# Router shift bias: per-partition product and sum on VectorE, then one ones-matmul, in place of sixteen broadcast matmuls

A Trainium2 kernel in raw Bass, reviewed for correctness before it was run.

## The reference

~~~python
import math
import numpy as np
import jax
import jax.numpy as jnp
from jax import lax
D_MODEL = 2048
BATCH = 1
SEQ = 256
DEPTH = 1
GRID_W = 64
N_MIXERS = 3
NORM_EPS = 1e-6
NEG_INF = -1e30
DA_HEADS = 8
DA_HEAD_DIM = 128
DA_WIDTH = DA_HEADS * 2 * DA_HEAD_DIM
DA_Q_BLOCK = 128
GLA_HEADS = 4
GLA_KEY_DIM = D_MODEL // 2
GLA_VAL_DIM = D_MODEL
GLA_DK = GLA_KEY_DIM // GLA_HEADS
GLA_DV = GLA_VAL_DIM // GLA_HEADS
GLA_GATE_RANK = 16
GLA_TAU = 16.0
GLA_CHUNK = 64
NA_HEADS = 64
NA_HEAD_DIM = 32
NA_WIDTH = NA_HEADS * NA_HEAD_DIM
NA_ROWS = 8
NA_COLS = 16
MOE_GROUPS = 4
MOE_EXPERTS_PER_GROUP = 8
MOE_EXPERTS = MOE_GROUPS * MOE_EXPERTS_PER_GROUP
MOE_TOP_K = 2
MOE_D_FF = 512
MOE_BLOCK = 128
kernel_name = "hybrid_diffattn_gla_natten_hmoe_encoder"
def rms_norm(x, g):
    xf = x.astype(jnp.float32)
    y = xf * lax.rsqrt(jnp.mean(xf * xf, axis=-1, keepdims=True) + NORM_EPS)
    return (y * g.astype(jnp.float32)).astype(x.dtype)
def lambda_init(layer_idx):
    return 0.8 - 0.6 * math.exp(-0.3 * layer_idx)
def alibi_slopes(n_heads):
    return jnp.asarray(2.0 ** (-8.0 * np.arange(1, n_heads + 1) / n_heads), dtype=jnp.float32)
def diff_attention(h, w_in, w_out, lam_q1, lam_k1, lam_q2, lam_k2, subln_g, lam_init):
    bsz, t, _ = h.shape
    f32 = jnp.float32
    q, k, v = jnp.split(h @ w_in, 3, axis=-1)
    q = q.reshape(bsz, t, DA_HEADS, 2, DA_HEAD_DIM) * DA_HEAD_DIM ** -0.5
    k = k.reshape(bsz, t, DA_HEADS, 2, DA_HEAD_DIM)
    v = v.reshape(bsz, t, DA_HEADS, 2 * DA_HEAD_DIM)
    lam = (jnp.exp(jnp.sum(lam_q1.astype(f32) * lam_k1.astype(f32)))
           - jnp.exp(jnp.sum(lam_q2.astype(f32) * lam_k2.astype(f32))) + lam_init)
    slopes = alibi_slopes(DA_HEADS)
    n_blk = t // DA_Q_BLOCK
    q_blocks = q.reshape(bsz, n_blk, DA_Q_BLOCK, DA_HEADS, 2, DA_HEAD_DIM).transpose(1, 0, 3, 4, 2, 5)
    k_t = k.transpose(0, 2, 3, 1, 4)
    v_t = v.transpose(0, 2, 1, 3)
    key_pos = jnp.arange(t)
    def block(args):
        q_blk, start = args
        s = jnp.einsum('bhiqd,bhikd->bhiqk', q_blk, k_t).astype(f32)
        q_pos = start + jnp.arange(DA_Q_BLOCK)
        dist = jnp.abs(q_pos[:, None] - key_pos[None, :]).astype(f32)
        p = jax.nn.softmax(s - slopes[None, :, None, None, None] * dist, axis=-1)
        a = p[:, :, 0] - lam * p[:, :, 1]
        return jnp.einsum('bhqk,bhkv->bhqv', a.astype(v_t.dtype), v_t)
    o = lax.map(block, (q_blocks, jnp.arange(n_blk, dtype=jnp.int32) * DA_Q_BLOCK))
    o = o.transpose(1, 0, 3, 2, 4).reshape(bsz, t, DA_HEADS, 2 * DA_HEAD_DIM)
    o = rms_norm(o, subln_g) * (1.0 - lam_init)
    return o.reshape(bsz, t, DA_WIDTH) @ w_out
def _gla_chunked(q, k, v, log_a):
    bsz, nh, t, dk = q.shape
    dv = v.shape[-1]
    cs = GLA_CHUNK
    n = t // cs
    q = q.reshape(bsz, nh, n, cs, dk)
    k = k.reshape(bsz, nh, n, cs, dk)
    v = v.reshape(bsz, nh, n, cs, dv)
    b = jnp.cumsum(log_a.reshape(bsz, nh, n, cs, dk), axis=3)
    b_end = b[:, :, :, -1:, :]
    q_in = q * jnp.exp(b)
    k_in = k * jnp.exp(-b)
    k_out = k * jnp.exp(b_end - b)
    lower = jnp.tril(jnp.ones((cs, cs), dtype=bool))
    att = jnp.where(lower, jnp.einsum('bhncd,bhnsd->bhncs', q_in, k_in), 0.0)
    o_intra = jnp.einsum('bhncs,bhnsv->bhncv', att, v)
    def step(state, xs):
        q_c, k_c, v_c, dec_c = xs
        o_c = jnp.einsum('bhcd,bhdv->bhcv', q_c, state)
        state = dec_c[..., None] * state + jnp.einsum('bhcd,bhcv->bhdv', k_c, v_c)
        return state, o_c
    xs = (jnp.moveaxis(q_in, 2, 0), jnp.moveaxis(k_out, 2, 0), jnp.moveaxis(v, 2, 0),
          jnp.moveaxis(jnp.exp(b_end[:, :, :, 0, :]), 2, 0))
    state0 = jnp.zeros((bsz, nh, dk, dv), jnp.float32)
    _, o_inter = lax.scan(step, state0, xs)
    return (o_intra + jnp.moveaxis(o_inter, 0, 2)).reshape(bsz, nh, t, dv)
def gla_mixer(h, w_in, gate_w2_f, gate_b_f, gate_w2_b, gate_b_b, norm_g, w_out):
    bsz, t, _ = h.shape
    f32 = jnp.float32
    cuts = [GLA_KEY_DIM, 2 * GLA_KEY_DIM, 2 * GLA_KEY_DIM + GLA_VAL_DIM, 2 * GLA_KEY_DIM + 2 * GLA_VAL_DIM]
    q, k, v, r, g_lr = jnp.split(h @ w_in, cuts, axis=-1)
    g_f, g_b = jnp.split(g_lr, 2, axis=-1)
    log_a_f = jax.nn.log_sigmoid((g_f @ gate_w2_f + gate_b_f).astype(f32)) / GLA_TAU
    log_a_b = jax.nn.log_sigmoid((g_b @ gate_w2_b + gate_b_b).astype(f32)) / GLA_TAU
    def heads(z, dh):
        return z.astype(f32).reshape(bsz, t, GLA_HEADS, dh).transpose(0, 2, 1, 3)
    qh = heads(q, GLA_DK) * GLA_DK ** -0.5
    kh = heads(k, GLA_DK)
    vh = heads(v, GLA_DV)
    o_fwd = _gla_chunked(qh, kh, vh, heads(log_a_f, GLA_DK))
    flip = lambda z: jnp.flip(z, axis=2)
    o_bwd = flip(_gla_chunked(flip(qh), flip(kh), flip(vh), flip(heads(log_a_b, GLA_DK))))
    o = (o_fwd + o_bwd).transpose(0, 2, 1, 3)
    o = rms_norm(o, norm_g) * jax.nn.silu(r.astype(f32)).reshape(bsz, t, GLA_HEADS, GLA_DV)
    return o.reshape(bsz, t, GLA_VAL_DIM).astype(h.dtype) @ w_out
def neighborhood_attention(h, w_in, rpb, w_out):
    bsz, t, _ = h.shape
    rows = t // GRID_W
    kr = min(NA_ROWS, rows)
    q, k, v = jnp.split(h @ w_in, 3, axis=-1)
    shape5 = (bsz, rows, GRID_W, NA_HEADS, NA_HEAD_DIM)
    q = q.reshape(shape5) * NA_HEAD_DIM ** -0.5
    k = k.reshape(shape5)
    v = v.reshape(shape5)
    col = np.arange(GRID_W)
    col_start = np.clip(col - NA_COLS // 2, 0, GRID_W - NA_COLS)
    in_window = (col[None, :] >= col_start[:, None]) & (col[None, :] < col_start[:, None] + NA_COLS)
    col_off = np.clip(col[None, :] - col[:, None] + NA_COLS - 1, 0, 2 * NA_COLS - 2)
    def row_block(r):
        r0 = jnp.clip(r - kr // 2, 0, rows - kr)
        k_band = lax.dynamic_slice_in_dim(k, r0, kr, axis=1)
        v_band = lax.dynamic_slice_in_dim(v, r0, kr, axis=1)
        q_row = lax.dynamic_index_in_dim(q, r, axis=1, keepdims=False)
        s = jnp.einsum('bqhd,bikhd->bhqik', q_row, k_band).astype(jnp.float32)
        row_off = r0 + jnp.arange(kr) - r + NA_ROWS - 1
        bias = rpb[:, row_off][:, :, col_off].transpose(0, 2, 1, 3)
        s = jnp.where(in_window[None, None, :, None, :], s + bias[None].astype(jnp.float32), NEG_INF)
        p = jax.nn.softmax(s.reshape(bsz, NA_HEADS, GRID_W, kr * GRID_W), axis=-1).reshape(s.shape)
        return jnp.einsum('bhqik,bikhd->bqhd', p.astype(v_band.dtype), v_band)
    o = lax.map(row_block, jnp.arange(rows, dtype=jnp.int32))
    o = o.transpose(1, 0, 2, 3, 4).reshape(bsz, t, NA_WIDTH)
    return o @ w_out
def _experts_sorted(hf, expert_id, weight, w_gu, w_d):
    n_tok, d = hf.shape
    n_exp = w_gu.shape[0]
    flat_e = expert_id.reshape(-1)
    n_asg = flat_e.shape[0]
    order = jnp.argsort(flat_e)
    sorted_e = flat_e[order]
    tok = order // MOE_TOP_K
    counts = jnp.bincount(flat_e, length=n_exp)
    start = jnp.cumsum(counts) - counts
    padded = (counts + MOE_BLOCK - 1) // MOE_BLOCK * MOE_BLOCK
    pad_end = jnp.cumsum(padded)
    pad_start = pad_end - padded
    slot = pad_start[sorted_e] + jnp.arange(n_asg) - start[sorted_e]
    n_blocks = -(-n_asg // MOE_BLOCK) + n_exp
    buf = jnp.zeros((n_blocks * MOE_BLOCK, d), hf.dtype).at[slot].set(hf[tok])
    block_e = jnp.minimum(jnp.searchsorted(pad_end, jnp.arange(n_blocks) * MOE_BLOCK, side='right'), n_exp - 1)
    def block(args):
        xb, e = args
        g, u = jnp.split(xb @ w_gu[e], 2, axis=-1)
        return (jax.nn.silu(g) * u) @ w_d[e]
    out = lax.map(block, (buf.reshape(n_blocks, MOE_BLOCK, d), block_e)).reshape(-1, d)
    contrib = out[slot] * weight.reshape(-1)[order][:, None].astype(out.dtype)
    return jnp.zeros((n_tok, d), out.dtype).at[tok].add(contrib)
def hierarchical_moe(h, rg_w, rg_b, re_w, re_b, w_gu, w_d):
    bsz, t, d = h.shape
    f32 = jnp.float32
    hf = h.reshape(-1, d)
    n_tok = hf.shape[0]
    g_prob = jax.nn.softmax((hf @ rg_w).astype(f32) + rg_b.astype(f32), axis=-1)
    g_p, g_idx = lax.top_k(g_prob, 1)
    e_logits = ((hf @ re_w).astype(f32) + re_b.astype(f32)).reshape(n_tok, MOE_GROUPS, MOE_EXPERTS_PER_GROUP)
    e_logits = e_logits[jnp.arange(n_tok), g_idx[:, 0]]
    e_p, e_idx = lax.top_k(jax.nn.softmax(e_logits, axis=-1), MOE_TOP_K)
    e_p = e_p / jnp.sum(e_p, axis=-1, keepdims=True)
    weight = g_p * e_p
    expert_id = g_idx * MOE_EXPERTS_PER_GROUP + e_idx
    return _experts_sorted(hf, expert_id, weight, w_gu, w_d).reshape(bsz, t, d)
def setup_inputs(seed: int = 0) -> dict:
    key = jax.random.key(seed)
    keys = jax.random.split(key, 40)
    D = D_MODEL
    n_da = len(range(0, DEPTH, N_MIXERS))
    n_gla = len(range(1, DEPTH, N_MIXERS))
    n_na = len(range(2, DEPTH, N_MIXERS))
    def nrm(i, shape, scale):
        return jax.random.normal(keys[i], shape, jnp.float32) * scale
    def gain(i, shape):
        return 1.0 + nrm(i, shape, 0.05)
    gla_in_cols = 2 * GLA_KEY_DIM + 2 * GLA_VAL_DIM + 2 * GLA_GATE_RANK
    return {
        "x": nrm(0, (BATCH, SEQ, D), 1.0),
        "c": nrm(1, (BATCH, D), 1.0),
        "ada_w": nrm(2, (DEPTH, D, 6 * D), 0.5 * D ** -0.5),
        "ada_b": nrm(3, (DEPTH, 6 * D), 0.02),
        "norm1_g": gain(4, (DEPTH, D)),
        "norm2_g": gain(5, (DEPTH, D)),
        "router_g_w": nrm(6, (DEPTH, D, MOE_GROUPS), D ** -0.5),
        "router_g_b": nrm(7, (DEPTH, MOE_GROUPS), 0.01),
        "router_e_w": nrm(8, (DEPTH, D, MOE_EXPERTS), D ** -0.5),
        "router_e_b": nrm(9, (DEPTH, MOE_EXPERTS), 0.01),
        "moe_w_gu": nrm(10, (DEPTH, MOE_EXPERTS, D, 2 * MOE_D_FF), D ** -0.5),
        "moe_w_d": nrm(11, (DEPTH, MOE_EXPERTS, MOE_D_FF, D), MOE_D_FF ** -0.5),
        "da_w_in": nrm(12, (n_da, D, 3 * DA_WIDTH), D ** -0.5),
        "da_w_out": nrm(13, (n_da, DA_WIDTH, D), DA_WIDTH ** -0.5),
        "da_lam_q1": nrm(14, (n_da, DA_HEAD_DIM), 0.1),
        "da_lam_k1": nrm(15, (n_da, DA_HEAD_DIM), 0.1),
        "da_lam_q2": nrm(16, (n_da, DA_HEAD_DIM), 0.1),
        "da_lam_k2": nrm(17, (n_da, DA_HEAD_DIM), 0.1),
        "da_subln_g": gain(18, (n_da, 2 * DA_HEAD_DIM)),
        "gla_w_in": nrm(19, (n_gla, D, gla_in_cols), D ** -0.5),
        "gla_gate_w2_f": nrm(20, (n_gla, GLA_GATE_RANK, GLA_KEY_DIM), GLA_GATE_RANK ** -0.5),
        "gla_gate_b_f": nrm(21, (n_gla, GLA_KEY_DIM), 0.1),
        "gla_gate_w2_b": nrm(22, (n_gla, GLA_GATE_RANK, GLA_KEY_DIM), GLA_GATE_RANK ** -0.5),
        "gla_gate_b_b": nrm(23, (n_gla, GLA_KEY_DIM), 0.1),
        "gla_norm_g": gain(24, (n_gla, GLA_DV)),
        "gla_w_out": nrm(25, (n_gla, GLA_VAL_DIM, D), GLA_VAL_DIM ** -0.5),
        "na_w_in": nrm(26, (n_na, D, 3 * NA_WIDTH), D ** -0.5),
        "na_rpb": nrm(27, (n_na, NA_HEADS, 2 * NA_ROWS - 1, 2 * NA_COLS - 1), 0.1),
        "na_w_out": nrm(28, (n_na, NA_WIDTH, D), NA_WIDTH ** -0.5),
        "final_g": gain(29, (D,)),
    }
def reference(x, c, ada_w, ada_b, norm1_g, norm2_g, router_g_w, router_g_b, router_e_w, router_e_b,
              moe_w_gu, moe_w_d, da_w_in, da_w_out, da_lam_q1, da_lam_k1, da_lam_q2, da_lam_k2, da_subln_g,
              gla_w_in, gla_gate_w2_f, gla_gate_b_f, gla_gate_w2_b, gla_gate_b_b, gla_norm_g, gla_w_out,
              na_w_in, na_rpb, na_w_out, final_g):
    cond = jax.nn.silu(c)
    for i in range(DEPTH):
        mod = (cond @ ada_w[i] + ada_b[i])[:, None, :]
        sh1, sc1, g1, sh2, sc2, g2 = jnp.split(mod, 6, axis=-1)
        hm = rms_norm(x, norm1_g[i]) * (1.0 + sc1) + sh1
        kind = i % N_MIXERS
        j = i // N_MIXERS
        if kind == 0:
            y = diff_attention(hm, da_w_in[j], da_w_out[j], da_lam_q1[j], da_lam_k1[j],
                               da_lam_q2[j], da_lam_k2[j], da_subln_g[j], lambda_init(i))
        elif kind == 1:
            y = gla_mixer(hm, gla_w_in[j], gla_gate_w2_f[j], gla_gate_b_f[j], gla_gate_w2_b[j],
                          gla_gate_b_b[j], gla_norm_g[j], gla_w_out[j])
        else:
            y = neighborhood_attention(hm, na_w_in[j], na_rpb[j], na_w_out[j])
        x = x + g1 * y
        hf = rms_norm(x, norm2_g[i]) * (1.0 + sc2) + sh2
        x = x + g2 * hierarchical_moe(hf, router_g_w[i], router_g_b[i], router_e_w[i], router_e_b[i],
                                      moe_w_gu[i], moe_w_d[i])
    return rms_norm(x, final_g)
_drawn_inputs = setup_inputs
def setup_inputs(seed=0):
    import zlib
    import numpy as np
    out = dict(_drawn_inputs(seed))
    spreads = {}
    factors = {'norm1_g': 2.988,
     'norm2_g': 3.071,
     'router_g_b': 8.0,
     'router_e_b': 8.0,
     'da_subln_g': 3.582}
    for name, (base, spread) in spreads.items():
        noise = np.random.default_rng([zlib.crc32(name.encode()), seed]).standard_normal(out[name].shape)
        drawn = base * np.exp(spread * noise) if base else spread * noise
        out[name] = jnp.asarray(drawn.astype(out[name].dtype))
    for name, factor in factors.items():
        out[name] = (out[name] * factor).astype(out[name].dtype)
    return out
~~~

## The kernel before

This version passed the check below.

Parts that the change does not touch are left out, as marked.

~~~python
import math
from contextlib import ExitStack
import concourse.bass as bass
from concourse import mybir
P = 128
T = 256
TT = T // P
D = 2048
KT = D // P
HEADS, HD = 8, 128
VD = 2 * HD
EXPERTS, GROUPS, PER_GROUP = 32, 4, 8
FF = 512
FT = FF // P
SLOTS = 32
QUAD = 4
MAIN = EXPERTS // QUAD
EXTRA = 16
ITEMS = EXPERTS + EXTRA
RUN = 4
EPS = 1e-6
LAM_INIT = 0.8 - 0.6 * math.exp(-0.3 * 0)
RING = 6
CH = 4096
OUT_CH = 8
QKV_CH = 3 * HEADS
MOE_CH0 = QKV_CH + OUT_CH
SPARE = ((0, 3), (1, 0), (1, 1), (1, 2))
ADA_BLK = 512
ADA_CH = 4
BIG = 1e30
# ... lines 32 to 44 left out
def encoder_layer(nc, x, c, ada_w, ada_b, norm1_g, norm2_g, router_g_w, router_g_b, router_e_w, router_e_b,
# ... lines 46 to 48 left out
    ALU, ACT, AX = mybir.AluOpType, mybir.ActivationFunctionType, mybir.AxisListType
    X = AX.X
    ctx = ExitStack()
    with ctx:
        def sb(name, shape, dt=f32):
            return ctx.enter_context(nc.sbuf_tensor(name, shape, dt))
        def sem(name):
            return ctx.enter_context(nc.semaphore(name))
# ... lines 57 to 59 left out
        region_b = sb("region_b", [P, 4096])
        arena = sb("arena", [P, 6656])
        held = sb("held", [P, CH])
        ident = sb("ident", [P, P])
        ones = sb("ones", [P, P])
        before = sb("before", [P, P])
        vcols = sb("vcols", [P, 54])
        adab = sb("adab", [P, 32])
        quads = sb("quads", [P, 80])
        mod = sb("mod", [P, 96])
        a1 = sb("a1", [P, KT])
        a2 = sb("a2", [P, KT])
        silu_c = sb("silu_c", [P, KT])
        router_w = sb("router_w", [P, KT, GROUPS + EXPERTS])
        router_b = sb("router_b", [P, GROUPS + EXPERTS])
        slot_no = sb("slot_no", [P, SLOTS])
# ... lines 76 to 83 left out
        over = [ada_ring[:, 1, 512 * i:512 * (i + 1)].rearrange("p (a b) -> p a b", a=EXTRA) for i in range(2)]
        junk = arena[:, 4864:5120]
        final_gain = ada_ring[:, 0, :]
        x_items = ada_ring[:, 2, :].rearrange("p (k s) -> p k s", k=KT)
        diag = ada_ring[:, 3, :].rearrange("p (k s) -> p k s", k=KT)
        gate1 = ada_ring[:, 2, :]
        def carve(start, *shape):
            n = math.prod(shape)
            v = arena[:, start:start + n]
            if len(shape) == 2:
                v = v.rearrange("p (a b) -> p a b", a=shape[0])
            if len(shape) == 3:
                v = v.rearrange("p (a b c) -> p a b c", a=shape[0], b=shape[1])
            return v
        q_t = carve(0, 2, 2, T)
        k_t = carve(1024, 2, 2, T)
        v_tok = carve(2048, 2, TT, VD)
        prob = carve(3072, TT, 2, T)
        prob_t = carve(4096, TT, TT, P)
        neg_dist = carve(4608, TT, T)
        o_norm = carve(5120, TT, VD)
        acc = carve(5632, 2, ADA_BLK)
        acc_turn, acc_turn_last = region_a[:, 7 * ADA_BLK:], carve(4608, ADA_BLK)
        x_nat = held[:].rearrange("p (a d) -> p a d", a=TT)
        raw_vecs, raw_adab = o_norm[:, 0, 0:P], o_norm[:, 1, 0:P]
        raw_quads = carve(3072, RUN * P)
        o_items = carve(0, D)
        gate2 = carve(2048, D)
        sel = carve(4096, TT, QUAD, SLOTS)
        sel_w = carve(4352, TT, QUAD, SLOTS)
        sel_t = carve(4608, TT, P)
        hid_s = [carve(4864 + 128 * i, P) for i in range(4)]
        hid_t = carve(5376, FT, SLOTS)
        y_tmp = carve(5504, TT, T)
        rank1 = carve(6016, TT, ITEMS)
        weight = carve(6112, TT, ITEMS)
        rt = carve(6208, 448)
        logits = rt[:, 0:72].rearrange("p (a n) -> p a n", a=TT)
        by_group = rt[:, 72:136].rearrange("p (a n) -> p a n", a=TT * GROUPS)
        chosen = rt[:, 136:200].rearrange("p (a n) -> p a n", a=TT)
        e_log, e_log2, e_hot1, e_hot2 = (rt[:, 200 + 16 * i:216 + 16 * i].rearrange("p (a n) -> p a n", a=TT)
                                         for i in range(4))
        g_hot, rt_exp_in = (rt[:, 264 + 8 * i:272 + 8 * i].rearrange("p (a n) -> p a n", a=TT) for i in range(2))
        r_top, r_got, r_e1, r_e2, rt_gap = (rt[:, 280 + 2 * i:282 + 2 * i] for i in range(5))
        back8 = rt[:, 290:298]
        rt_n = [rt[:, 298 + 32 * i:330 + 32 * i] for i in range(4)]
        item_no, item_a, item_b = rt[:, 0:16], rt[:, 16:32], rt[:, 32:48]
        extra_i = sb("extra_i", [P, EXTRA + 1], i32)
        psum = ctx.enter_context(nc.psum_tensor("psum", [P, 8, 512], f32))
        B_Q, B_K, B_V, B_S, B_AT, B_O, B_MOD = 0, 1, 2, 3, 5, 6, 7
        EARLY = ((0, 0), (0, 1), (1, 2), (0, 2), (1, 0), (1, 1))
        STEPS = ((0, 2), (2, 4), (4, 8), (8, 12), (12, 16))
        SHIFTED = (1, 2, 4, 6, 8)
        HALF_CH = CH // 2
        EARLY_BANK = (B_Q, B_K, B_S + 1, B_V, B_AT, B_O)
        B_LOGIT = 2
        OUT_BANK = (B_Q, B_K, B_AT, B_O, B_S, B_S + 1, B_AT, B_O)
        PAIR = OUT_CH - 2
        PAIR_ORDER = ((0, PAIR), (0, PAIR + 1), (1, PAIR), (1, PAIR + 1))
        PAIR_BANK = (B_AT, B_O, B_MOD, B_S)
        PAIR_AFTER = (3, 4, 4, 5)
        GATE1_BANK = (B_V, B_S, B_S + 1, B_MOD)
        B_G, B_GU, B_HT, B_D = 0, 4, 5, 6
        C_G, N1_G, F_G, SUB_G, LAM = 0, 16, 32, 48, 50
        QUAD_B, N2_QUAD = 2 * KT, 4 * KT
        SH1, SC1, G1, SH2, SC2, G2 = (KT * i for i in range(6))
        ssq, rstd = stat[:, 0:2], stat[:, 2:4]
        neg_max = stat[:, 4:8].rearrange("p (a b) -> p a b", a=2)
        den = stat[:, 8:12].rearrange("p (a b) -> p a b", a=2)
        rden = stat[:, 12:16].rearrange("p (a b) -> p a b", a=2)
        neg_lam = stat[:, 16:17]
        lam_tmp = stat[:, 17:21]
        osq, omid = stat[:, 21:23], stat[:, 23:25]
        ssq8 = stat[:, 26:42].rearrange("p (a b) -> p a b", a=2)
        w_loaded = [sem(f"w_loaded{i}") for i in range(RING)]
        spare_loaded = [sem(f"spare_loaded{i}") for i in range(len(SPARE))]
        w_used = sem("w_used")
        early_loaded = [sem(f"early_loaded{i}") for i in range(6)]
        pair_loaded = [sem(f"pair_loaded{i}") for i in range(6)]
        early_done, part_done, part_kept, rest_done, rest_ready = map(
            sem, ("early_done", "part_done", "part_kept", "rest_done", "rest_ready"))
        ada_loaded = [sem(f"ada_loaded{i}") for i in range(ADA_CH)]
        ada_used = sem("ada_used")
        vecs_loaded, x_loaded, router_loaded, x_again = map(sem, ("vecs_loaded", "x_loaded", "router_loaded",
                                                                  "x_again"))
        consts_step, consts_ready = sem("consts_step"), sem("consts_ready")
        dist_ready, spare_ready = sem("dist_ready"), sem("spare_ready")
        dve_step, act_step = sem("dve_step"), sem("act_step")
        vecs_transposed, cols_ready = sem("vecs_transposed"), sem("cols_ready")
        silu_exp = sem("silu_exp")
        lam_prod, lam_summed, lam_exp = sem("lam_prod"), sem("lam_summed"), sem("lam_exp")
        x_squared, x_mean, x_root, x_scaled = map(sem, ("x_squared", "x_mean", "x_root", "x_scaled"))
        x_transposed, x_copied = sem("x_transposed"), sem("x_copied")
        mod_summed, mod_ready = sem("mod_summed"), sem("mod_ready")
        acc_turned, x_turned = sem("acc_turned"), sem("x_turned")
        a1_ready, h_ready = sem("a1_ready"), sem("h_ready")
        qkv_ready = sem("qkv_ready")
        s_done, s_read, max_ready, e_done, a_ready = map(sem, ("s_done", "s_read", "max_ready", "e_done", "a_ready"))
        at_done, at_copied, o_done, o_squared, o_mean, o_root, o_rstd, o_normed, ot_done, ot_copied = map(
            sem, ("at_done", "at_copied", "o_done", "o_squared", "o_mean", "o_root", "o_rstd", "o_normed",
                  "ot_done", "ot_copied"))
        last_d, last_o, part_squared, part_gained, scaled = map(
            sem, ("last_d", "last_o", "part_squared", "part_gained", "scaled"))
        last_loaded = [sem(f"last_loaded{i}") for i in range(4)]
        diag_ready, gate_spread, gate_ready = sem("diag_ready"), sem("gate_spread"), sem("gate_ready")
        pair_done = sem("pair_done")
        y_read, x1_ready, x1_squared = sem("y_read"), sem("x1_ready"), sem("x1_squared")
        x1_mean, x1_root = sem("x1_mean"), sem("x1_root")
        x1_transposed, x1_copied, logits_added, router_scaled, bias_spread, y_started = map(
            sem, ("x1_transposed", "x1_copied", "logits_added", "router_scaled", "bias_spread", "y_started"))
        shifted, route_exp, assigned, ranked, tables_ready = map(
            sem, ("shifted", "route_exp", "assigned", "ranked", "tables_ready"))
        selw_ready, counted = sem("selw_ready"), sem("counted")
        sel_ready, selt_done, selt_copied, gathered, items_ready = map(
            sem, ("sel_ready", "selt_done", "selt_copied", "gathered", "items_ready"))
        gate_exp, hid_ready, ht_done, ht_copied, o_ready, o_gated, y_done, y_added = map(
            sem, ("gate_exp", "hid_ready", "ht_done", "ht_copied", "o_ready", "o_gated",
                  "y_done", "y_added"))
        x2_ready, x2_mean, x2_root, out_ready, stored, fin_step = map(
            sem, ("x2_ready", "x2_mean", "x2_root", "out_ready", "stored", "fin_step"))
        w_in = da_w_in[0].rearrange("(k p) n -> p k n", p=P)
        w_out = da_w_out[0].rearrange("(k p) n -> p k n", p=P)
        w_ada = ada_w[0].rearrange("(k p) n -> p k n", p=P)
        def w_gu(e):
            return moe_w_gu[0, bass.ds(e, 1), :, :].rearrange("e (j p kk) n -> p (e j) (kk n)", p=P, kk=RUN)
        def w_d(e):
            return moe_w_d[0, bass.ds(e, 1), :, :].rearrange("e (j p kk) n -> p (e j) (kk n)", p=P, kk=2)
        def hidden_tiles(rows):
            return rows.rearrange("p (two j q kk) -> p two j kk q", two=2, j=2, kk=2)
        def early_cols(j):
            return slice(D * j, D * j + 2 * VD)
        def pair_cols(j):
            return slice(2 * VD + D * j, 4 * VD + D * j)
        def half_slot(s, half):
            return ring[:, s, HALF_CH * half:HALF_CH * (half + 1)].rearrange("p (k n) -> p k n", k=4)
        def wide_slot(s):
            return ring[:, s, :].rearrange("p (k n) -> p k n", k=8)
        def part0(i, j):
            return region_a[:, 512 * (3 * i + j + 1):512 * (3 * i + j + 2)]
        def part1(i, j):
            return held[:, 512 * (3 * i + j):512 * (3 * i + j + 1)]
        def whole_loads(n):
            return n // RING + 1 - (2 if n % RING < 3 else 1)
        def slot16(s):
            return ring[:, s, :].rearrange("p (k n) -> p k n", k=KT)
        def moe_at(m, j):
# ... lines 230 to 242 left out
        SECOND_GU, FIRST_DOWN, SECOND_DOWN = 4, 8, 10
        SCALED = 1024
# ... lines 245 to 271 left out
        def _(sp):
# ... lines 273 to 314 left out
            for kk in range(RUN):
                sp.dma_start(by_quad[:, kk, :, 0:GROUPS],
                             router_g_w[0].rearrange("(j p kk) n -> p kk j n", p=P, kk=RUN)[:, kk, :, :])\
                    .then_inc(router_loaded, 16)
                sp.dma_start(by_quad[:, kk, :, GROUPS:],
                             router_e_w[0].rearrange("(j p kk) n -> p kk j n", p=P, kk=RUN)[:, kk, :, :])\
                    .then_inc(router_loaded, 16)
            sp.dma_start(router_b[:, 0:GROUPS], router_g_b[0:1, :].to_broadcast([P, GROUPS])).then_inc(router_loaded, 16)
            sp.dma_start(router_b[:, GROUPS:],
                         router_e_b[0:1, :].to_broadcast([P, EXPERTS])).then_inc(router_loaded, 16)
            for ch in range(OUT_CH):
                n = QKV_CH + ch
# ... lines 327 to 389 left out
        def _(gp):
            step = Chain(gp, consts_step)
            nc.gpsimd.memset(ones[:], 1.0).then_inc(consts_ready, 1)
            step.link(nc.gpsimd.memset(ident[:], 0.0))
            nc.gpsimd.affine_select(out=ident[:], in_=ident[:], compare_op=ALU.not_equal, fill=1.0, base=0,
# ... lines 395 to 398 left out
            nc.gpsimd.iota(slot_no[:], pattern=[[1, SLOTS]], base=1, channel_multiplier=0,
                           allow_small_or_imprecise_dtypes=True).then_inc(consts_ready, 1)
            nc.gpsimd.iota(neg_dist, pattern=[[P, TT], [-1, T]], base=0, channel_multiplier=1,
                           allow_small_or_imprecise_dtypes=True).then_inc(dist_ready, 1)
            def load_ada(b, col, halves=False):
                for j in range(ADA_CH):
# ... lines 405 to 442 left out
        def _(pe):
# ... lines 444 to 453 left out
            pe.wait_ge(lam_prod, 1)
            mm(psum[:, B_O, 0:2], ones[:], lam_tmp[:, 0:2], start=True, stop=True).then_inc(lam_summed, 1)
            def sum_mod(b, par):
                natural = isinstance(b, int) and b < 8
# ... lines 458 to 664 left out
            def spread_diag(n, b):
                mm(psum[:, b, :], ones[:], diag[:, 4 * n:4 * n + 4, :].rearrange("p a b -> p (a b)"),
                   start=True, stop=True).then_inc(gate_spread, 1)
            def out_half(ch, a, bank):
                n = QKV_CH + ch
                for k in range(KT):
                    last = mm(psum[:, bank, 0:VD], attn_t[:, k, P * a:P * (a + 1)], slot16(n % RING)[:, k, :],
                              start=k == 0, stop=k == KT - 1)
                return last
            def out_part(ch, k0, k1):
                n = QKV_CH + ch
                for a in range(TT):
                    for k in range(k0, k1):
                        last = mm(psum[:, OUT_BANK[ch], VD * a:VD * (a + 1)], attn_t[:, k, P * a:P * (a + 1)],
                                  slot16(n % RING)[:, k, :], start=k == 0 and a == 0, stop=k == KT - 1,
                                  skip_group_check=True)
                if k1 == KT:
                    last.then_inc(w_used, 1)
# ... lines 683 to 699 left out
            def transpose_x1(ch):
                pe.wait_ge(x1_ready, ch // 2 * 2 + 2)
                if ch >= 2:
                    pe.wait_ge(x1_copied, ch - 1)
                for k in range(2):
                    for a in range(TT):
                        at = k * T + a * P
                        last = nc.tensor.transpose(psum[:, ch % 2, at:at + P], x_res[:, a, P * (2 * ch + k):P * (2 * ch + k + 1)],
                                                   ident[:])
                last.then_inc(x1_transposed, 1)
            def transpose_last(a):
                pe.wait_ge(x1_ready, PAIR + 2 * a + 2)
                pe.wait_ge(x1_copied, PAIR - 1 + a)
                for k in range(4):
                    cols = slice(P * (2 * PAIR + k), P * (2 * PAIR + k + 1))
                    last = nc.tensor.transpose(psum[:, a, P * k:P * (k + 1)], x_res[:, a, cols], ident[:])
                last.then_inc(x1_transposed, 1)
            def add_logits_last(a):
                pe.wait_ge(x1_copied, PAIR + a + 1)
                rows = x1_t[:, a, :, :].rearrange("p k t -> p (k t)")
                for k in range(4):
                    last = mm(psum[:, B_LOGIT, 36 * a:36 * (a + 1)], rows[:, P * k:P * (k + 1)],
                              router_wa[:, 2 * PAIR + k, :], start=False, stop=k == 3, skip_group_check=True)
                last.then_inc(logits_added, 1)
            def add_logits(ch):
                pe.wait_ge(x1_copied, ch + 1)
                if ch == 0:
                    pe.wait_ge(router_scaled, 1)
                for a in range(TT):
                    for k in range(2):
                        last = mm(psum[:, B_LOGIT, 36 * a:36 * (a + 1)], x1_t[:, ch % 2, k, P * a:P * (a + 1)],
                                  router_wa[:, 2 * ch + k, :], start=ch == 0 and a == 0 and k == 0, stop=False,
                                  skip_group_check=True)
                last.then_inc(logits_added, 1)
            pe.wait_ge(diag_ready, 1)
            pe.wait_ge(qkv_ready, QKV_CH - 6)
            sum_mod(23, 1)
            for i, b in enumerate(GATE1_BANK):
                if b == B_MOD:
                    pe.wait_ge(mod_ready, 24)
                spread_diag(i, b)
            for ch in range(2, PAIR):
                out_loaded(ch)
                out_part(ch, 0, KT)
                if ch == 2:
                    pe.wait_ge(gate_ready, 4)
                    pe.wait_ge(router_loaded, 160)
                    for k in range(KT):
                        last = mm(psum[:, B_MOD, 0:36], mod[:, SH2 + k:SH2 + k + 1].to_broadcast([P, P]),
                                  router_w[:, k, :], start=k == 0, stop=k == KT - 1)
                    last.then_inc(bias_spread, 1)
                if ch == 3:
                    transpose_x1(0)
                    transpose_x1(1)
                if ch == 4:
                    add_logits(0)
                    add_logits(1)
                    transpose_x1(2)
                    transpose_x1(3)
                if ch == 5:
                    add_logits(2)
                    add_logits(3)
            for i, (a, ch) in enumerate(PAIR_ORDER):
                if a == 0:
                    out_loaded(ch)
                pe.wait_ge(y_read, PAIR_AFTER[i])
                last = out_half(ch, a, PAIR_BANK[i])
                last.then_inc(w_used if a else pair_done, 1)
                if i == 0:
                    transpose_x1(4)
                    transpose_x1(5)
                if i == 1:
                    add_logits(4)
                    add_logits(5)
                if i == 2:
                    transpose_last(0)
            add_logits_last(0)
            transpose_last(1)
            add_logits_last(1)
            pe.wait_ge(assigned, 1)
            mm(psum[:, B_HT, 0:32], before[:], chosen[:, 0, :], start=True, stop=True)
            mm(psum[:, B_HT, 32:64], before[:], chosen[:, 1, :], start=True, stop=False)
            mm(psum[:, B_HT, 32:64], ones[:], chosen[:, 0, :], start=False, stop=True).then_inc(ranked, 1)
            mm(psum[:, B_D + 1, 0:32], ones[:], chosen[:, 0, :], start=True, stop=False)
            mm(psum[:, B_D + 1, 0:32], ones[:], chosen[:, 1, :], start=False, stop=True).then_inc(counted, 1)
            def moe_group(g, first=False, tail=False):
                pe.wait_ge(sel_ready, g + 1)
                if not first:
                    pe.wait_ge(y_added, g * 8)
                def gather(q):
                    for kk in range(4):
                        for a in range(TT):
                            k = 4 * q + kk
                            last = mm(psum[:, B_G + q, P * kk:P * (kk + 1)], x_res[:, a, P * k:P * (k + 1)],
                                      sel[:, a, :, :].rearrange("p a b -> p (a b)"), start=a == 0, stop=a == TT - 1)
                    last.then_inc(gathered, 1)
                def last_two():
                    m = g * QUAD + 2
                    for i, turn in ((2, 0), (3, SECOND_GU)):
                        for j in range(4):
# ... lines 800 to 803 left out
                            for kk in range(4):
                                k = 4 * j + kk
                                w = hidden_tiles(ring[:, s, 2 * FF * kk:2 * FF * (kk + 1)])
                                for n in range(4):
                                    last = mm(psum[32 * n:32 * n + 32, B_GU, 0:256].rearrange("p (a b) -> p a b", a=2),
                                              x_items[:, k, SLOTS * i:SLOTS * (i + 1)], w[:, :, n // 2, n % 2, :],
                                              start=k == 0, stop=k == KT - 1)
# ... lines 811 to 815 left out
                    for j in range(2):
# ... lines 817 to 819 left out
                        for kk in range(2):
                            k = 2 * j + kk
                            for n in range(4):
                                last = mm(psum[32 * n:32 * n + 32, B_D, :], hid_t[:, k, :], w[:, kk, n, :],
                                          start=k == 0, stop=k == FT - 1)
                        last.then_inc(w_used, 1)
                    pe.wait_ge(ht_copied, g * QUAD + 4)
                    def products(q):
# ... lines 828 to 834 left out
                        for k in range(FT):
                            for n in range(4):
                                last = mm(psum[32 * n:32 * n + 32, B_D + (q + 1) % 2, 0:P], hid_t2[:, k, :],
                                          last_block(q)[:, k, P * n:P * (n + 1)], start=k == 0, stop=k == FT - 1)
                        last.then_inc(last_d, 1)
                    def add(q):
                        pe.wait_ge(last_o, 4 * (q + 1))
                        for a in range(TT):
                            p = TT * q + a
                            if p >= 4:
                                pe.wait_ge(y_added, g * 8 + (p - 3))
                            mm(psum[:, B_G + p % 4, :], sel_t[:, a, :], o_items[:, 512 * q:512 * (q + 1)],
                               start=True, stop=True).then_inc(y_done, 1)
                    products(0)
                    products(1)
# ... lines 850 to 918 left out
                for a in range(TT):
                    for n in range(4):
# ... lines 921 to 926 left out
                        mm(psum[:, B_G + n, :], sel_t[:, a, :], o_items[:, 512 * n:512 * (n + 1)],
                           start=True, stop=True).then_inc(y_done, 1)
            moe_group(0, first=True)
            pe.wait_ge(tables_ready, 1)
# ... lines 931 to 941 left out
        def _(act):
            A = nc.scalar.activation
# ... lines 944 to 1006 left out
            def modulate(s):
                act.wait_ge(a1_ready, s + 1)
                act.wait_ge(mod_ready, SHIFTED[s])
                for k in range(*STEPS[s]):
                    A(h_t[:, k, :], h_t[:, k, :], ACT.Identity, scale=a1[:, k:k + 1],
                      bias=mod[:, SH1 + k:SH1 + k + 1]).then_inc(h_ready, 1)
            def keep_part(q, u):
                j, i = u // 2, u % 2
# ... lines 1015 to 1074 left out
            def keep_x1(i):
                act.wait_ge(x1_transposed, i + 1)
                if i >= 2:
                    act.wait_ge(logits_added, i - 1)
                A(x1_t[:, i % 2, :, :].rearrange("p k t -> p (k t)"), psum[:, i % 2, :], ACT.Copy)\
                    .then_inc(x1_copied, 1)
            for ch in range(PAIR):
                act.wait_ge(x1_ready, ch + 1)
# ... lines 1083 to 1105 left out
            def moe_group(g, first=False, tail=False):
                for i in range(QUAD):
# ... lines 1108 to 1119 left out
                    if first and i == 1:
                        act.wait_ge(w_used, MOE_CH0 + RING + 2)
                        A(region_a[:].rearrange("p (j q kk) -> p j kk q", j=TT * 4, kk=RUN),
                          region_b[:].rearrange("p (j kk q) -> p j kk q", j=TT * 4, kk=RUN), ACT.Copy).then_inc(y_started, 1)
                        keep_spread(gate2, 5, True)
                    if first and i == 2:
# ... lines 1126 to 1154 left out
        def _(dve):
# ... lines 1156 to 1158 left out
            dve.wait_ge(vecs_transposed, 2)
            v.tensor_copy(vcols[:], psum[:, B_MOD, 0:54]).then_inc(cols_ready, 1)
            step.link(v.tensor_copy(adab[:], psum[:, B_MOD, 128:160]))
            v.tensor_copy(quads[:].rearrange("p (j kk) -> p kk j", kk=RUN),
                          psum[:, B_MOD, 256:384].rearrange("p (kk j) -> p kk j", kk=RUN)[:, :, 0:20]).then_inc(cols_ready, 1)
            dve.wait_ge(cols_ready, 1)
            v.tensor_tensor(lam_tmp[:, 0:2], vcols[:, LAM:LAM + 2], vcols[:, LAM + 2:LAM + 4], ALU.mult)\
# ... lines 1166 to 1198 left out
            def keep_first(b):
# ... lines 1200 to 1207 left out
                else:
                    at = slice(4 * (b // 2), 4 * (b // 2) + 4)
                    vec = SH1 if b % 2 else SC1
                    v.tensor_tensor(mod[:, vec + at.start:vec + at.stop], src, adab[:, vec + at.start:vec + at.stop],
                                    ALU.add).then_inc(mod_ready, 1)
                    if b % 2:
                        return
                dve.wait_ge(mod_ready, b + 1)
                v.scalar_tensor_tensor(out=a1[:, at], in0=mod[:, SC1 + at.start:SC1 + at.stop], scalar=1.0,
                                       in1=vcols[:, N1_G + at.start:N1_G + at.stop],
                                       op0=ALU.add, op1=ALU.mult).then_inc(a1_ready, 1)
# ... lines 1219 to 1237 left out
            def add_bias(h):
                step.link(v.tensor_scalar(neg_dist, neg_dist, 0.5, None, ALU.mult))
                for a in range(TT):
# ... lines 1241 to 1245 left out
                    dve.wait_ge(s_read, h * 2 + (a + 1))
                    v.reduce_max(neg_max[:, a, :], prob[:, a, :, :], X, negate=True).then_inc(max_ready, 1)
            def combine(h):
                for a in range(TT):
# ... lines 1250 to 1278 left out
                chunks(first, 2)
                keep_rest(h, 1)
                chunks(first + 2, 3)
                keep_rest(h, 2)
                out_rstd(h - 1)
            def head(h, first, ahead=4):
                add_bias(h - 1)
                combine(h - 1)
                chunks(first, 8)
                out_rstd(h - 1)
                chunks(first + 8, ahead)
            chunks(32, 4)
            add_bias(0)
            combine(0)
            chunks(36, 2)
            out_rstd(0)
            rest_head(2, 38)
            rest_head(3, 43)
            head(4, 48)
            head(5, 60)
            head(6, 72)
            head(7, 84, ahead=1)
            add_bias(HEADS - 1)
            keep_mod(22, 0, 88)
            combine(HEADS - 1)
            ada_chunk(23, 1, 1)
            ada_chunk(23, 1, 2)
            out_rstd(HEADS - 1)
            ada_chunk(23, 1, 3)
            dve.wait_ge(mod_ready, 23)
            step.link(v.scalar_tensor_tensor(out=a2[:], in0=mod[:, SC2:SC2 + KT], scalar=1.0,
                                             in1=quads[:, N2_QUAD:N2_QUAD + KT], op0=ALU.add, op1=ALU.mult))
            dve.wait_ge(router_loaded, 160)
            v.tensor_tensor(router_wa, router_w[:], a2[:].unsqueeze(2).to_broadcast([P, KT, 36]), ALU.mult)\
                .then_inc(router_scaled, 1)
            keep_mod(23, 1, 92)
            dve.wait_ge(gate_ready, 4)
            dve.wait_ge(x_turned, 4 * TT)
            for ch in range(PAIR):
                cols = slice(VD * ch, VD * (ch + 1))
                dve.wait_ge(w_used, QKV_CH + ch + 1)
                if ch:
                    dve.wait_ge(x1_ready, ch)
                v.tensor_tensor(y_tmp, psum[:, OUT_BANK[ch], :].rearrange("p (a n) -> p a n", a=TT),
                                gate1[:, cols].unsqueeze(1).to_broadcast([P, TT, VD]), ALU.mult).then_inc(y_read, 1)
                dve.wait_ge(y_read, ch + 1)
                for a in range(TT):
                    x1 = out_chunk(x_res[:, a, :], ch)
                    ins = v.tensor_tensor(x1, x1, by_feature(y_tmp[:, a, :]), ALU.add)
                ins.then_inc(x1_ready, 1)
                if ch == 2:
                    dve.wait_ge(bias_spread, 1)
                    step.link(v.tensor_tensor(router_b[:], router_b[:], psum[:, B_MOD, 0:36], ALU.add))
            step.link(v.tensor_scalar(back8, slot_no[:, 0:8], -1.0, 9.0, ALU.mult, ALU.add))
            for i, (a, ch) in enumerate(PAIR_ORDER):
                cols = slice(VD * ch, VD * (ch + 1))
                if a == 0:
                    dve.wait_ge(pair_done, i + 1)
                else:
                    dve.wait_ge(w_used, QKV_CH + ch + 1)
                dve.wait_ge(x1_ready, PAIR + i)
                v.tensor_tensor(y_tmp[:, a, :], psum[:, PAIR_BANK[i], 0:VD], gate1[:, cols], ALU.mult).then_inc(y_read, 1)
                dve.wait_ge(y_read, PAIR + i + 1)
                x1 = out_chunk(x_res[:, a, :], ch)
                v.tensor_tensor(x1, x1, by_feature(y_tmp[:, a, :]), ALU.add).then_inc(x1_ready, 1)
            dve.wait_ge(x1_squared, OUT_CH * TT)
            step.link(v.reduce_sum(ssq, ssq8, X))
            v.tensor_scalar(rstd, ssq, 1.0 / D, EPS, ALU.mult, ALU.add).then_inc(x1_mean, 1)
            dve.wait_ge(x1_root, 1)
            step.link(v.reciprocal(rstd, rstd))
            dve.wait_ge(logits_added, OUT_CH)
            for a in range(TT):
                step.link(v.scalar_tensor_tensor(out=logits[:, a, :], in0=psum[:, B_LOGIT, 36 * a:36 * (a + 1)],
# ... lines 1352 to 1354 left out
            def first_max(hot, src, n, top, back, got):
                shape = [P, TT, n]
                step.link(v.reduce_max(top, src, X))
                step.link(v.tensor_tensor(hot, src, top.unsqueeze(2).to_broadcast(shape), ALU.is_equal))
                step.link(v.tensor_tensor(hot, hot, back.unsqueeze(1).to_broadcast(shape), ALU.mult))
                step.link(v.reduce_max(got, hot, X))
                step.link(v.tensor_tensor(hot, hot, got.unsqueeze(2).to_broadcast(shape), ALU.is_equal))
            first_max(g_hot, lg, GROUPS, r_top, back8[:, 4:8], r_got)
            v.tensor_tensor(rt_exp_in, lg, r_top.unsqueeze(2).to_broadcast([P, TT, GROUPS]), ALU.subtract)\
                .then_inc(shifted, 1)
            for a in range(TT):
                part = by_group[:, GROUPS * a:GROUPS * (a + 1), :]
                step.link(v.tensor_tensor(part, logits[:, a, GROUPS:].rearrange("p (g e) -> p g e", g=GROUPS),
                                          g_hot[:, a, :].unsqueeze(2).to_broadcast([P, GROUPS, PER_GROUP]),
                                          ALU.mult))
                step.link(v.reduce_sum(e_log[:, a, :], part.rearrange("p g e -> p e g"), X))
            first_max(e_hot1, e_log, PER_GROUP, r_e1, back8, r_got)
            step.link(v.scalar_tensor_tensor(out=e_log2, in0=e_hot1, scalar=-BIG, in1=e_log, op0=ALU.mult,
# ... lines 1373 to 1376 left out
            def outer(dst, per_expert):
                for a in range(TT):
                    ins = v.tensor_tensor(dst[:, a, :].rearrange("p (g e) -> p g e", g=GROUPS),
                                          g_hot[:, a, :].unsqueeze(2).to_broadcast([P, GROUPS, PER_GROUP]),
                                          per_expert[:, a:a + 1, :].to_broadcast([P, GROUPS, PER_GROUP]), ALU.mult)
                    if a < TT - 1:
# ... lines 1383 to 1390 left out
            def weigh():
                dve.wait_ge(counted, 1)
                step.link(v.tensor_copy(counts, psum[:, B_D + 1, 0:32]))
                dve.wait_ge(route_exp, 2)
                step.link(v.reduce_sum(r_top, rt_exp_in, X))
                step.link(v.reciprocal(r_top, r_top))
                step.link(v.tensor_scalar_add(r_got, rt_gap, 1.0))
                step.link(v.reciprocal(r_got, r_got))
                step.link(v.tensor_tensor(r_e1, r_top, r_got, ALU.mult))
                step.link(v.tensor_tensor(r_e2, r_e1, rt_gap, ALU.mult))
                step.link(v.tensor_tensor(e_hot1, e_hot1, r_e1.unsqueeze(2).to_broadcast([P, TT, PER_GROUP]), ALU.mult))
                step.link(v.tensor_tensor(e_hot2, e_hot2, r_e2.unsqueeze(2).to_broadcast([P, TT, PER_GROUP]), ALU.mult))
                step.link(v.tensor_tensor(e_hot1, e_hot1, e_hot2, ALU.add))
                step.link(outer(weight[:, :, 0:EXPERTS], e_hot1))
# ... lines 1405 to 1442 left out
            def moe_group(g, tab, first_group=False, tail=False):
# ... lines 1444 to 1518 left out
                if first_group:
                    dve.wait_ge(gate_ready, 12)
                    dve.wait_ge(o_ready, 4 * QUAD)
                    for n in range(4):
                        cols = slice(512 * n, 512 * (n + 1))
                        v.tensor_tensor(o_items[:, cols], o_items[:, cols], gate2[:, cols], ALU.mult)\
                            .then_inc(o_gated, 1)
                    dve.wait_ge(y_started, 1)
                for a in range(TT):
                    for n in range(4):
# ... lines 1529 to 1552 left out
            dve.wait_ge(part_squared, 4 * TT)
            v.reduce_sum(ssq, ssq8[:, :, 0:4], X).then_inc(x2_ready, 1)
            dve.wait_ge(x2_ready, 1)
            v.tensor_scalar(rstd, ssq, 1.0 / D, EPS, ALU.mult, ALU.add).then_inc(x2_mean, 1)
# ... lines 1557 to 1564 left out
_INS = ['x', 'c', 'ada_w', 'ada_b', 'norm1_g', 'norm2_g', 'router_g_w', 'router_g_b', 'router_e_w', 'router_e_b',
        'moe_w_gu', 'moe_w_d', 'da_w_in', 'da_w_out', 'da_lam_q1', 'da_lam_k1', 'da_lam_q2', 'da_lam_k2',
        'da_subln_g', 'final_g']
def kernel(**inputs):
# ... lines 1569 to 1574 left out
    for name in _INS:
        a = _np.ascontiguousarray(inputs[name])
        arrays[f"in_{name}_dram"] = a
        args.append(nc.dram_tensor(f"in_{name}_dram", a.shape, _mybir.dt.from_np(a.dtype), kind="ExternalInput").ap())
    args.append(nc.dram_tensor("out_0_dram", inputs["x"].shape, _mybir.dt.float32, kind="ExternalOutput").ap())
# ... lines 1580 to 1583 left out
~~~

## The change

The router bias that comes from the `SH2` modulation is the sum over all features of shift times `router_w`, copied to every partition. The old code spent sixteen TensorE matmuls with a broadcast stationary operand on it, in the middle of the output projection. The new code multiplies `router_w` by the shift columns and sums over `k` on VectorE while it would otherwise wait for the gate. TensorE then needs a single `ones` matmul to sum over partitions and spread the result. Scratch space comes from arena columns that are not in use at that point.

~~~diff
--- before.py
+++ after.py
@@ -127,8 +127,10 @@
         r_top, r_got, r_e1, r_e2, rt_gap = (rt[:, 280 + 2 * i:282 + 2 * i] for i in range(5))
         back8 = rt[:, 290:298]
         rt_n = [rt[:, 298 + 32 * i:330 + 32 * i] for i in range(4)]
         item_no, item_a, item_b = rt[:, 0:16], rt[:, 16:32], rt[:, 32:48]
+        bias_parts = arena[:, 5504:6080].rearrange("p (k n) -> p k n", k=KT)
+        bias_part = arena[:, 6080:6116]
         extra_i = sb("extra_i", [P, EXTRA + 1], i32)
         psum = ctx.enter_context(nc.psum_tensor("psum", [P, 8, 512], f32))
         B_Q, B_K, B_V, B_S, B_AT, B_O, B_MOD = 0, 1, 2, 3, 5, 6, 7
         EARLY = ((0, 0), (0, 1), (1, 2), (0, 2), (1, 0), (1, 1))
@@ -188,10 +190,11 @@
         diag_ready, gate_spread, gate_ready = sem("diag_ready"), sem("gate_spread"), sem("gate_ready")
         pair_done = sem("pair_done")
         y_read, x1_ready, x1_squared = sem("y_read"), sem("x1_ready"), sem("x1_squared")
         x1_mean, x1_root = sem("x1_mean"), sem("x1_root")
-        x1_transposed, x1_copied, logits_added, router_scaled, bias_spread, y_started = map(
-            sem, ("x1_transposed", "x1_copied", "logits_added", "router_scaled", "bias_spread", "y_started"))
+        x1_transposed, x1_copied, logits_added, router_scaled, bias_parted, bias_spread, y_started = map(
+            sem, ("x1_transposed", "x1_copied", "logits_added", "router_scaled", "bias_parted", "bias_spread",
+                  "y_started"))
         shifted, route_exp, assigned, ranked, tables_ready = map(
             sem, ("shifted", "route_exp", "assigned", "ranked", "tables_ready"))
         selw_ready, counted = sem("selw_ready"), sem("counted")
         sel_ready, selt_done, selt_copied, gathered, items_ready = map(
@@ -742,13 +745,10 @@
                 out_loaded(ch)
                 out_part(ch, 0, KT)
                 if ch == 2:
                     pe.wait_ge(gate_ready, 4)
-                    pe.wait_ge(router_loaded, 160)
-                    for k in range(KT):
-                        last = mm(psum[:, B_MOD, 0:36], mod[:, SH2 + k:SH2 + k + 1].to_broadcast([P, P]),
-                                  router_w[:, k, :], start=k == 0, stop=k == KT - 1)
-                    last.then_inc(bias_spread, 1)
+                    pe.wait_ge(bias_parted, 1)
+                    mm(psum[:, B_MOD, 0:36], ones[:], bias_part, start=True, stop=True).then_inc(bias_spread, 1)
                 if ch == 3:
                     transpose_x1(0)
                     transpose_x1(1)
                 if ch == 4:
@@ -1311,8 +1311,11 @@
             dve.wait_ge(router_loaded, 160)
             v.tensor_tensor(router_wa, router_w[:], a2[:].unsqueeze(2).to_broadcast([P, KT, 36]), ALU.mult)\
                 .then_inc(router_scaled, 1)
             keep_mod(23, 1, 92)
+            step.link(v.tensor_tensor(bias_parts, router_w[:], mod[:, SH2:SH2 + KT].unsqueeze(2).to_broadcast([P, KT, 36]),
+                                      ALU.mult))
+            v.reduce_sum(bias_part, bias_parts.rearrange("p k n -> p n k"), X).then_inc(bias_parted, 1)
             dve.wait_ge(gate_ready, 4)
             dve.wait_ge(x_turned, 4 * TT)
             for ch in range(PAIR):
                 cols = slice(VD * ch, VD * (ch + 1))
~~~

## The check

The check is the build for the chip, then a run in the instruction-level simulator with its race detector on. The run must end, and the outputs must be finite and agree with the reference within bounds. The ways it can end:

A. it passes
B. a data race: two accesses to the same memory (SBUF, PSUM or DRAM) that nothing orders, a PSUM bank conflict among them
C. a semaphore race: a wait that different increments can meet, or an increment or clear that is not ordered with a wait and can change what the wait sees
D. deadlock or hang: instructions wait on each other for ever, whether the build finds the cycle, the simulator stops, or the run times out
E. NaN or inf turns up in an output or on the way
F. wrong values: finite, but they differ from the reference by more than the check allows
G. a read of memory that was never written or still holds another tile's data, or an access out of bounds
H. the build refuses the kernel: no space, an operand or instruction that the hardware rules do not allow, or a check of the builder such as low-precision accumulation
I. the chip stops the program with an error

## The review, before the run

**Algebra and layout.** The old group summed `mod[p, SH2+k] * router_w[p, k, n]` over p and k. The new code sums over k into `bias_part[p, n]`, and `ones` sums over p and spreads the result. The pairing of k and p is unchanged. Only fp32 rounding moves, so a routing flip needs a near tie.

**Shapes.** 16 × 36 = 576 fills `5504:6080` exactly, and `bias_part` is 36 wide at `6080:6116`. The reduce over `"p k n -> p n k"` has the same form as the existing `e_log` reduce. All operands start at partition 0.

**Inputs.** `router_w` is covered by `dve.wait_ge(router_loaded, 160)`: eight loads plus two make 10 × 16. The `SH2` columns are written before `dve.wait_ge(mod_ready, 23)`. `router_wa` cannot alias `router_w`, because the old matmuls read the raw weights after that wait.

**Overlap with `acc`.** `acc[0]` is `5632:6144`. Its last block is 22, and `keep_mod(22, 0, 88)` comes earlier. Block 23 uses parity 1 at `6144:6656`, which is clear of both new views. The body of `keep_mod` is not shown; it must wait on `mod_summed`.

**Overlap with `o_norm`.** `5504:5632` is the tail of `o_norm[:, 1]`. TensorE's head-7 transposes must precede `sum_mod(23, 1)`: nothing between that call and `for ch in range(2, PAIR)` transposes, and chunk 2 needs all of `attn_t`. Matmuls complete in order, so `keep_mod(23, 1, 92)` covers those reads.

**RAW inside the new pair.** `step.link` on the product orders it before `reduce_sum`. `bias_parted` goes 0 to 1 and TensorE waits for 1.

**PSUM.** `B_MOD` is free after `gate_ready` 4. VectorE reads it after `bias_spread` 1. Its next writer is pair item 2, which waits for `y_read` 4, and that increment follows the `router_b` add in VectorE order.

**Deadlock.** `bias_parted` depends only on work before the chunk loop, and TensorE needs it at chunk 2. There is no cycle.

**Later reuse of `bias_part`.** `rank1` and `weight` overlap it but are written well after `dve.wait_ge(bias_spread, 1)`.

**Overlap with `y_tmp`: least trust.** `y_tmp` is `5504:6016`, so it lies wholly inside `bias_parts`. `v.reduce_sum(bias_part, bias_parts...)` reads all 576 columns and increments only `bias_parted`. VectorE never waits for `bias_parted`. Its next data instruction is chunk 0's `v.tensor_tensor(y_tmp, psum[:, OUT_BANK[ch], :]...)`, which overwrites 512 of those columns.

The waits between them are `gate_ready` 4, `x_turned` 8 and `w_used` `QKV_CH + 1`. None of them follows from the reduce:
- `gate_ready` comes from the gate spreads, which need `mod_ready` 24 at most, and that is incremented before the product.
- `w_used` 25 comes from output chunk 0 on TensorE.
- TensorE first looks at `bias_parted` at chunk 2, after chunks 0 and 1.

The loop's own protection, `if ch: dve.wait_ge(x1_ready, ch)`, is skipped at chunk 0.

That guard matters as evidence. `x1_ready` is VectorE's own semaphore, and its only use there is to finish the adds that read `y_tmp` before `y_tmp` is written again. The pair loop does the same with `dve.wait_ge(x1_ready, PAIR + i)`. So this kernel orders even a same-engine write after read by semaphore. The Trainium skill (VectorE: DVE Perf Modes) says the drain between VectorE instructions is not a data-visibility fence. The values would probably come out right, since the reduce is issued long before, but a detector that asks for a semaphore edge finds none. If program order on one engine suffices for a write after read, the change passes. `dve.wait_ge(bias_parted, 1)` before the chunk loop, or scratch outside `y_tmp`, would settle it.

Chances: A 0.37, B 0.54, C 0.01, D 0.02, E 0.01, F 0.02, G 0.01, H 0.02, I 0.00.

Forecast: B

## The result

The version failed with a data race.

~~~text
RaceCondition: Single-core race (core 0)
WRITE(arena) without proper synchronization with prior op READ(arena) which is DVE instruction #562, but this WRITE is only synchronized with DVE instructions through #561.
Prior Instruction I-6331 : DVE TensorReduce wait:S[dve_step]>=357 out=[dt.float32@arena_set+6080:[[6656, 128], [1, 36]]] in=[dt.float32@arena_set+5504:[[6656, 128], [1, 36], [36, 16]]] op=AluOpType.add axis=AxisListType.X  update:S[bias_parted]++1
Current Instruction I-6335 : DVE TensorTensor wait:S[w_used]>=25 out=[dt.float32@arena_set+5504:[[6656, 128], [1, 512]]] in=[dt.float32@psum_set:[[4096, 128], [1, 512]], dt.float32@ada_ring_set+4096:[[8192, 128], [0, 2], [1, 256]]] op=AluOpType.mult  update:S[y_read]++1
~~~

## The repair

A later version passed the same check. Against the failing version:

~~~diff
--- before.py
+++ after.py
@@ -1309,18 +1309,19 @@
             step.link(v.scalar_tensor_tensor(out=a2[:], in0=mod[:, SC2:SC2 + KT], scalar=1.0,
                                              in1=quads[:, N2_QUAD:N2_QUAD + KT], op0=ALU.add, op1=ALU.mult))
             dve.wait_ge(router_loaded, 160)
             v.tensor_tensor(router_wa, router_w[:], a2[:].unsqueeze(2).to_broadcast([P, KT, 36]), ALU.mult)\
                 .then_inc(router_scaled, 1)
             keep_mod(23, 1, 92)
             step.link(v.tensor_tensor(bias_parts, router_w[:], mod[:, SH2:SH2 + KT].unsqueeze(2).to_broadcast([P, KT, 36]),
                                       ALU.mult))
             v.reduce_sum(bias_part, bias_parts.rearrange("p k n -> p n k"), X).then_inc(bias_parted, 1)
+            dve.wait_ge(bias_parted, 1)
             dve.wait_ge(gate_ready, 4)
             dve.wait_ge(x_turned, 4 * TT)
             for ch in range(PAIR):
                 cols = slice(VD * ch, VD * (ch + 1))
                 dve.wait_ge(w_used, QKV_CH + ch + 1)
                 if ch:
                     dve.wait_ge(x1_ready, ch)
                 v.tensor_tensor(y_tmp, psum[:, OUT_BANK[ch], :].rearrange("p (a n) -> p a n", a=TT),
                                 gate1[:, cols].unsqueeze(1).to_broadcast([P, TT, VD]), ALU.mult).then_inc(y_read, 1)
~~~

## Why

The new scratch lies over a buffer that the next VectorE step fills. `bias_parts = arena[:, 5504:6080]` has 16 × 36 = 576 columns. `y_tmp = carve(5504, TT, T)` has 2 × 256 = 512 columns, 5504 to 6015. Every column of `y_tmp` is therefore also a column of `bias_parts`.

On VectorE the order in the code is as follows:

1. The product writes `bias_parts` through `step.link`.
2. `v.reduce_sum(bias_part, bias_parts.rearrange("p k n -> p n k"), X)` reads all 576 columns and increments `bias_parted`.
3. The engine passes waits for `gate_ready` 4, `x_turned` 4 × 2 = 8 and `w_used`.
4. `v.tensor_tensor(y_tmp, ...)` writes 512 of those columns.

The message names steps 2 and 4. The prior instruction reads `arena_set+5504` as `[1, 36], [36, 16]` and updates `bias_parted`. The current one writes 512 columns from `arena_set+5504` after `w_used` ≥ 25. Since `QKV_CH` is 3 × 8 = 24, 25 is `QKV_CH + ch + 1` with `ch` = 0, the first trip of the chunk loop.

The write is ordered after DVE instructions "through #561", and the reduce is #562. The reduce itself waits for `dve_step` ≥ 357. This fits the product being #561, although the message does not say which instruction #561 is.

No wait before the write implies that the reduce has finished. The only semaphore the reduce raises is `bias_parted`, and only TensorE waits for it, inside `if ch == 2:`. The increment that brings `w_used` to 25 belongs to output chunk 0, ahead of that wait. The guard `if ch: dve.wait_ge(x1_ready, ch)` is skipped at `ch` = 0. Before the change this was harmless as far as the check sees: that version passed with the same guard, so it left no earlier access to those columns unordered with this write.

The repair is one line, `dve.wait_ge(bias_parted, 1)`, placed after the reduce and before the loop. VectorE now stops until the reduce has completed, so its read of 5504 to 6079 is over before `y_tmp` is written. This is a real ordering and not a silenced check: no write to `y_tmp` in the chunk or pair loops can start before it. It adds no cycle, because the reduce precedes the wait on the same engine and needs nothing that comes after. The wait consumes nothing, so TensorE's wait for `bias_parted` still sees 1.

The other lines of that diff are context, and the algebra, the TensorE matmul and the views are unchanged. The repaired version passes with the same overlap, so the overlap alone was not the fault; the missing order was.

The run does not show whether the values of the failing version were wrong, since the tool stopped at the race. Moving the scratch out of `y_tmp` might also serve, but that was not run.

## On a chip

The evidence shows only the checker's objection; no chip run is shown. The Trainium skill's page "VectorE: DVE Perf Modes" says the drain between two VectorE instructions is not a data-visibility fence and reports stale reads after writes on one engine, but it measures no write that overtakes an earlier read. Harm here is therefore unproven, and it looks unlikely for a reduce issued ahead of the write in an in-order queue.

## The review in hindsight

The review was right and named the pair of instructions that the tool reported. The deciding step was placing `y_tmp` at 5504:6016 inside `bias_parts`, and then asking of each of the three waits whether it followed from the reduce. It found that `w_used` 25 comes from chunk 0, before TensorE looks at `bias_parted`.

It then used the loop's existing `x1_ready` guard as evidence that this kernel orders even a same-engine write after read by semaphore. That turned an uncertain rule of the detector into a forecast. Its first proposed cure, `dve.wait_ge(bias_parted, 1)` before the chunk loop, is the line the repair adds.

The passing repair also bears out its other closures, such as those for `acc`, `o_norm` and `B_MOD`.

## What to carry to other kernels

When a change puts scratch into a shared arena, list every named view over the same columns, and find the next writer as well as the last user. For that next writer, follow each wait back and ask whether it can be met before the scratch's last reader has finished. Program order on one engine did not satisfy this race detector: a write after a read on VectorE needed a semaphore edge. A semaphore that only another engine waits for gives no such edge unless that engine's later increments come back to the writer.
